# A change to a kernel

A Trainium2 kernel in raw Bass. Each change is traced through the code before it is run; then its result is given, and at the end why.

## The inputs

From the reference program:

~~~python
D_MODEL = 2048
BATCH = 1
SEQ = 256
DEPTH = 1
MEM_LEN = 256
RWKV_HEADS = 16
RWKV_HEAD_DIM = 64
RWKV_WIDTH = RWKV_HEADS * RWKV_HEAD_DIM
ATT_Q_HEADS = 16
ATT_KV_HEADS = 4
ATT_HEAD_DIM = 64
ATT_WIDTH = ATT_Q_HEADS * ATT_HEAD_DIM
ATT_KV_WIDTH = ATT_KV_HEADS * ATT_HEAD_DIM
MIX_WIDTH = RWKV_WIDTH + ATT_WIDTH
WINDOW = 128
BLOCK = 128
DECAY_RANK = 96
ICLR_RANK = 96
VRES_RANK = 64
GATE_RANK = 256
GN_EPS = 64e-5
RWKV_COLS = 3 * RWKV_WIDTH + 2 * DECAY_RANK + 2 * ICLR_RANK + GATE_RANK
IN_COLS = RWKV_COLS + ATT_WIDTH + 2 * ATT_KV_WIDTH
N_BUCKETS = 32
MAX_DISTANCE = 128
XATT_HEADS = 4
XATT_HEAD_DIM = 128
XATT_WIDTH = XATT_HEADS * XATT_HEAD_DIM
N_GROUPS = 4
EXPERTS_PER_GROUP = 8
TOP_K = 2
D_EXPERT = 512
EPS = 1e-6
NEG_INF = -1e30
kernel_name = "hymba_rwkv7_swa_hmoe_encoder"
~~~

The reference program's inputs, by name, type and shape:

~~~text
x: float32 [1, 256, 2048]
mem: float32 [1, 256, 2048]
w_in: float32 [1, 2048, 5248]
shift_prev: float32 [1, 3712]
shift_next: float32 [1, 3712]
decay_w0: float32 [1, 2, 1024]
decay_w2: float32 [1, 2, 96, 1024]
iclr_a0: float32 [1, 2, 1024]
iclr_a2: float32 [1, 2, 96, 1024]
gate_w2: float32 [1, 256, 1024]
vres_v0: float32 [0, 1024]
vres_w1: float32 [0, 1024, 64]
vres_w2: float32 [0, 64, 1024]
k_k: float32 [1, 1024]
k_a: float32 [1, 1024]
r_k: float32 [1, 1024]
ln_x_gain: float32 [1, 1024]
ln_x_bias: float32 [1, 1024]
att_sink: float32 [1, 16]
att_out_gain: float32 [1, 1024]
rel_bias_table: float32 [32, 16]
w_out: float32 [1, 2048, 2048]
norm_mix: float32 [1, 2048]
norm_xatt: float32 [1, 2048]
mem_norm: float32 [1, 2048]
xatt_wq: float32 [1, 2048, 512]
xatt_wk: float32 [1, 2048, 512]
xatt_wv: float32 [1, 2048, 512]
xatt_wo: float32 [1, 512, 2048]
norm_moe: float32 [1, 2048]
router_coarse_w: float32 [1, 2048, 4]
router_coarse_b: float32 [1, 4]
router_fine_w: float32 [1, 2048, 32]
router_fine_b: float32 [1, 4, 8]
expert_w_gate: float32 [1, 4, 8, 2048, 512]
expert_w_up: float32 [1, 4, 8, 2048, 512]
expert_w_down: float32 [1, 4, 8, 512, 2048]
final_norm: float32 [2048]
~~~

## The kernel

This version passes the check below. Parts that the changes do not touch are left out, as marked.

~~~python
import math
from contextlib import ExitStack
import numpy as np
import concourse.bass as bass
from concourse import mybir
F32 = mybir.dt.float32
I32 = mybir.dt.int32
ALU = mybir.AluOpType
ACT = mybir.ActivationFunctionType
AX = mybir.AxisListType
ds = bass.ds
P = 128
D, T, TB = 2048, 256, 2
KD = D // P
C = 1024
CT = C // P
DR = 96
CH = 64
NCH = T // CH
AH = 16
BAND = 3 * P
# ... lines 22 to 24 left out
EPS, GN_EPS = 1e-6, 64e-5
# ... lines 26 to 62 left out
    def add(self, ins):
        ins.then_inc(self.sem, 1)
        self.n += 1
# ... lines 66 to 71 left out
        self.before = self.base + self.n
# ... lines 73 to 80 left out
def encoder(nc, a, out):
    with ExitStack() as ctx:
# ... lines 83 to 94 left out
        gg = sb("gg", [P, CT, T])
# ... lines 96 to 98 left out
        dprm = sb("dprm", [P, 40])
        st = sb("st", [P, 64])
        exps = sb("exps", [P, 32])
        warm = sb("warm", [P, 1])[:]
        ps = ctx.enter_context(nc.psum_tensor("ps", [P, 8, 512], F32))
# ... lines 104 to 123 left out
        bias = late[:, 0:4 * BAND].rearrange("p (i e j) -> p i e j", i=2, e=2)
        prob = late[:, 1536:2560].rearrange("p (i e j) -> p i e j", i=2, e=2)
        probT = late[:, 2560:3584].rearrange("p (i e b q) -> p i e b q", i=2, e=2, b=2)
        yaT = hnT[:, CT:KD, :]
        Vtok = hnT[:, 0:CT, :].rearrange("p c t -> p (c t)").rearrange("p (b n) -> p b n", b=2)
# ... lines 129 to 154 left out
        Yp, DEV, VAR, DSQ, BNS = (nrm_[:, i] for i in range(5))
        ew = tokAf[:, 0:4096].rearrange("p (i t) -> p i t", t=T)
        (KKR, SQ, CS0, CS1, Q0, Q1, QA, E_R0, E_B0, E_A0, E_R1, E_B1, E_A1, KD0, KD1, BON) = range(16)
# ... lines 158 to 199 left out
        RA = RC + 640
        stream = [(w_in[:, :, RC:RC + 384], 384), (w_in[:, :, RC + 384:RC + 640], 256), (w_in[:, :, RA + C:RA + C + F], F)]
        stream += [(w_in[:, :, RA + F * n:RA + F * n + F], F) for n in range(2)]
        stream += [(w_in[:, :, F * n:F * n + F], F) for n in range(6)]
        stream += [(w_out[:, :, F * n:F * n + F], F) for n in range(4)]
        stream += [(a[n].rearrange("(k p) n -> p k n", p=P), F) for n in ("xatt_wk", "xatt_wv", "xatt_wq")]
        stream += [(a["xatt_wo"].rearrange("(k p) n -> p k n", p=P), D)]
        where = [0, 1, 2] + [(n + 1) % 2 for n in range(3, 11)] + [(n + 1) % 3 for n in range(11, 19)]
        uses = [where[:n + 1].count(where[n]) for n in range(19)]
        static = [where.count(s) for s in range(3)]
        pieces = [8 if n in (3, 4) else 1 for n in range(19)]
        arrived = [16 * sum(pieces[m] for m in range(n + 1) if where[m] == where[n]) for n in range(19)]
        begun = [max(arrived[n] for n in range(19) if where[n] == s) for s in range(3)]
        L_OUT, L_K, L_V, L_Q, L_O = 11, 15, 16, 17, 18
        landed = [sem(f"landed{s}") for s in range(3)]
# ... lines 215 to 221 stand in the diff
        rw_mu rw_dsq rw_var rw_out op_mm op_add xk_mm xk_ev xs_mm xs_max xs_exp xs_p xs_tr xs_trev xo_mm xo_ev
        xw_mm xw_add r_wr r_rows r_tr r_ev r_evv r_mm r_m r_pos r_posok r_oh r_ohv r_tab r_tabok r_cnt r_cntv
        m_gate m_sil m_up m_hg m_tr m_xe m_htr m_hT m_dn m_ya m_yv r_oht r_ohtok r_vals r_pick fin_a comb added w_part gate_rest fin_o pool_step""".split()
        S = {n: sem(n) for n in names}
        PLACE = (ring[:, 2, :], ring[:, 0, :], rest[:, 0:SLOT], ring[:, 1, :])
        PLACE_SEM = (landed[2], landed[0], S["landed_b"], landed[1])
        PLACE_BASE = (begun[2], begun[0], 0, begun[1])
        KA = (SLOT - 5120) // F
        def in_k(m):
            return PLACE[m % 4].rearrange("p (k n) -> p k n", n=F)
        def in_d(m):
            return PLACE[m % 4].rearrange("p (k n) -> p k n", n=D)
        block = ctx.enter_context(nc.Block())
        def rows(eng, part, done="par_in"):
            def by(v, n):
# ... lines 237 to 249 left out
        def _(sp):
# ... lines 251 to 254 left out
            for n in range(19):
# ... lines 256 to 265 left out
                if n == 12:
                    sp.wait_ge(S["rw_yp"], CT)
# ... lines 268 to 356 left out
                quad(q, 4 * q)
            quad(NE // 4 - 1, NE - 4, ends=True)
            with sp.If(blocks > 1):
                with sp.Fori(1, blocks) as b:
                    quad(0, b * NE, begins=True)
                    with sp.Fori(1, NE // 4 - 1) as q:
                        quad(q, b * NE + 4 * q)
                    quad(NE // 4 - 1, b * NE + (NE - 4), ends=True)
            ov = out.rearrange("(b p) d -> p b d", p=P)
            for b in range(TB):
                for n, done in ((0, "fin_a"), (1, "fin_o")):
                    q = slice(D // 2 * n, D // 2 * n + D // 2)
                    sp.wait_ge(S[done], 2 * b + 2)
                    sp.dma_start(ov[:, b, q], tokA[:, b, q]).then_inc(S["out_done"], 16)
            sp.wait_ge(S["out_done"], 16 * 4)
        @block.gpsimd
        def _(pool):
            pool.memset(warm, 1.0)
            pool.memset(praw[:, :, :], 0.0).then_inc(S["zeroed"], 1)
            pool.memset(raw[:, :, 0:1], 0.0)
            pool.memset(raw[:, :, T + 1:T + 2], 0.0).then_inc(S["zeroed"], 1)
            pool.memset(exps[:, 0:8], 0.0)
            rows(pool, 2, "par_in_pool")
            pool.wait_ge(S["hn_done"], 1)
            pool.memset(tokAf[:, 2048:3072], 0.0).then_inc(S["zeroed"], 1)
            pool.wait_ge(used[2], 1)
            for dst, src in ((bucket, a["bucket"]), (relT, a["rel_bias_table"]), (band, a["band"])):
                pool.dma_start(dst, src).then_inc(S["rel_in"], 16)
            pool.dma_start(sinkb, bass.AP(tensor=a["att_sink"].tensor, offset=0, ap=[[0, P], [1, AH]])).then_inc(S["rel_in"], 16)
            pool.wait_ge(S["rel_ok"], 1)
            pool.dma_start(wrel.ap(), relw).then_inc(S["wrel_out"], 16)
            pool.wait_ge(S["wrel_out"], 16)
            for jq in range(8):
                if jq >= 2:
                    pool.wait_ge(S["sc_sum"], 2 * jq - 2)
                toep = bass.AP(tensor=wrel, offset=512 * (8 * (jq // 4) + jq % 4), ap=[[1, P], [4 * 512, 2], [1, BAND]])
                pool.dma_start(bias[:, jq % 2], toep).then_inc(S[f"bias_in{jq % 2}"], 16)
# ... lines 394 to 396 left out
            eye = cst[:, IC:IC + CH].unsqueeze(1).broadcast_to([P, 2, CH])
            for n in range(4 * CT):
                pool.wait_ge(S["rw_mask"], n + 1)
                pool.tensor_tensor(PRN[1][:, n % 4, :, 1, :], GB[:, n % 4, :, 0, :], eye, ALU.add).then_inc(S["rw_r1"], 1)
            pool.wait_ge(S["rw_tte"], 4 * CT)
            pool.dma_start(tokA[:], a["x"].rearrange("(b p) d -> p b d", p=P)).then_inc(S["x2_in"], 16)
            pool.dma_start(memtok, a["mem"].rearrange("(b p) d -> p b d", p=P)).then_inc(S["mem_in"], 16)
            pool.wait_ge(S["hn_tr"], 16)
# ... lines 405 to 444 left out
        def _(act):
# ... lines 446 to 449 left out
            A(warm, warm, ACT.Sqrt)
            def squares(n, ready, value):
                src, junk = NORMS[n][0], NORMS[n][1]
                act.wait_ge(ready, value)
                for b in range(TB):
                    A(junk[:, b, :], src[:, b, :], ACT.Square, accum_out=stat(n, 0)[:, b:b + 1]).then_inc(S["sq_done"], 1)
            def std(n, turn_):
                act.wait_ge(S["var_done"], turn_)
                A(stat(n, 2), stat(n, 1), ACT.Sqrt).then_inc(S["std_done"], 1)
            def turned(n):
                dst, g = NORMS[n][3], NORMS[n][4]
                for k in range(2, KD, 4):
                    act.wait_ge(S["hn_tr"], KD // 2 * n + k // 2 + 1)
                    for c in (k, k + 1):
                        src = ps[:, k // 2, T * (c % 2):T * (c % 2) + T]
                        ins = A(dst[:, c, :], src, ACT.Copy, scale=prm[:, g + c:g + c + 1])
                    ins.then_inc(S["hn_ev_a"], 1)
            for b in range(TB):
                act.wait_ge(S[f"x_in{b}"], 16)
                A(tokB[:, b, :], tokA[:, b, :], ACT.Square, accum_out=stat(0, 0)[:, b:b + 1]).then_inc(S["sq_done"], 1)
                act.wait_ge(S["first_var"], b + 1)
                A(stat(0, 2)[:, b:b + 1], stat(0, 1)[:, b:b + 1], ACT.Sqrt).then_inc(S["first_std"], 1)
            act.wait_ge(S["prm_ok"], 1)
            turned(0)
            def tile_raw(m, n, rows_):
                act.wait_ge(S["tile_mm"], m + 1)
                if n >= 2:
                    act.wait_ge(S["tile_sh"], n - 1)
                A(raw[0:rows_, n % 2, 1:T + 1], ps[0:rows_, m % 2, 0:T], ACT.Copy).then_inc(S["tile_ev"], 1)
            def lora_out(c):
                act.wait_ge(S["lora_mm"], c + 1)
                for z in range(2):
                    A(sw[:, z, c, :], ps[:, 2 + z, 0:T], ACT.Sigmoid, bias=prm[:, P_W0 + 8 * z + c:P_W0 + 8 * z + c + 1])
                    A(aa[:, z, c, :], ps[:, 4 + z, 0:T], ACT.Sigmoid, bias=prm[:, P_A0 + 8 * z + c:P_A0 + 8 * z + c + 1])
# ... lines 484 to 487 left out
            act.wait_ge(S["tile_sh"], 5)
            A(lact[0:64, 0:3, :], lact[0:64, 0:3, :], ACT.Tanh).then_inc(S["lora_act"], 1)
            A(lact[:, 3:5, :], lact[:, 3:5, :], ACT.Sigmoid).then_inc(S["lora_act"], 1)
            act.wait_ge(S["zeroed"], 3)
            for m in range(6, 18):
                act.wait_ge(S["tile_mm"], m)
                src = ps[:, (m - 1) % 2, 0:T]
                if m < 8:
                    A(kx[0:64, m - 6, 0, :], src[0:64], ACT.Copy)
                    A(kx[64:128, m - 6, 1, :], src[64:128], ACT.Copy).then_inc(S["tile_ev"], 1)
                elif m < 10:
                    A(vtok[:, m - 8, :], src, ACT.Copy).then_inc(S["tile_ev"], 1)
                else:
                    A(qT[:, m - 10, :], src, ACT.Copy).then_inc(S["tile_ev"], 1)
                if m > 10:
                    lora_out(m - 11)
            lora_out(CT - 1)
            def pt_out(i):
                act.wait_ge(S["pt_tr"], i + 1)
                if i >= 2:
                    act.wait_ge(S["o_mm"], i - 1)
                A(probT[:, i % 2].rearrange("p e b q -> p (e b q)"), ps[:, 6 + i % 2, :], ACT.Copy).then_inc(S["pt_ev"], 1)
            def exp_scores(i):
                jq, qb = i // 2, i % 2
                act.wait_ge(S["sc_max"], i + 1)
                for e in range(2):
                    h = 8 * (jq // 4) + jq % 4 + 4 * e
                    ins = A(prob[:, i % 2, e, :], prob[:, i % 2, e, :], ACT.Exp, bias=negm[:, qb, h:h + 1],
                            accum_out=den[:, qb, h:h + 1])
                ins.then_inc(S["pr_done"], 1)
            gam = exps[:, 0:8]
            def exponential(p, n, now=False):
                if n == 0:
# ... lines 521 to 527 stand in the diff
                    A(gam[:, q], exps[:, 16:19] if n == 3 else exps[:, 28:31], ACT.Exp, scale=-C0).then_inc(S["rw_exp"], 1)
                elif n < 8:
                    to, of, sign = ((E_R0, Q0, -1), (E_B0, Q0, 1), (E_A0, QA, -1), None, (E_R1, Q1, -1), (E_B1, Q1, 1), (E_A1, CS1, 1))[n]
# ... lines 531 to 540 stand in the diff
                    pt_out(j - 1)
                if j < 16:
                    exp_scores(j)
                if j == 17:
                    act.wait_ge(S["sc_sum"], 17)
                    A(skt, skt, ACT.Exp).then_inc(S["ya_sq"], 1)
                if j == 18:
                    act.wait_ge(S["ya_done"], 18)
                    for b in range(TB):
                        A(yajunk[:, b, :], ya[:, b, :], ACT.Square, accum_out=stat(4, 0)[:, b:b + 1]).then_inc(S["ya_sq"], 1)
                if j == 20:
                    for n in range(8):
                        exponential(0, n, now=True)
                    std(4, 1)
                if j == 21:
                    key_norm(0)
            for c in range(CT):
                act.wait_ge(S["ya_tr"], c // 2 * 2 + 2)
                A(yaT[:, c, :], ps[:, 2 + c // 2, T * (c % 2):T * (c % 2) + T], ACT.Copy,
                  scale=prm[:, P_AG + c:P_AG + c + 1]).then_inc(S["ya_ev"], 1)
            def pair_(p, first, last, next_):
                if first:
                    act.wait_ge(S["zeroed"], 4)
# ... lines 564 to 570 stand in the diff
                    A(NB[:, g], ps[:, 2 * g, P:F], ACT.Copy).then_inc(S["rw_x0ev"], 1)
                for n in range(24):
                    l, g = n // 4, n % 4
                    if n == 7:
                        continue
                    act.wait_ge(S["rw_pt"], 24 * p + n + 1)
# ... lines 577 to 602 stand in the diff
                pair_(i + 1, False, False, True)
            pair_(CT - 2, False, False, False)
            pair_(CT - 1, False, True, False)
            head_std(CT - 1)
            squares(1, S["mem_in"], 16)
            std(1, 2)
            turned(1)
            squares(2, S["op_add"], 8)
            std(2, 3)
            for f in range(4):
                act.wait_ge(S["xk_mm"], f + 1)
                A(kxT[:, f, :], ps[:, f, 0:T], ACT.Copy).then_inc(S["xk_ev"], 1)
            for b in range(TB):
                act.wait_ge(S["xk_mm"], 5 + b)
                A(vx[:, b, :], ps[:, 4 + b, :], ACT.Copy).then_inc(S["xk_ev"], 1)
            turned(2)
            def queries(f):
                act.wait_ge(S["xk_mm"], 7 + f)
                A(qxT[:, f, :], ps[:, f % 2, 0:T], ACT.Copy).then_inc(S["xk_ev"], 1)
            def exp_head(h):
                act.wait_ge(S["xs_max"], h + 1)
                for b in range(TB):
                    k = 2 * h + b
                    A(xp[:, h, b, :], ps[:, 2 + h % 2, T * b:T * b + T], ACT.Exp, bias=exps[:, 8 + k:9 + k], scale=XD ** -0.5,
# ... lines 627 to 645 left out
            A(warm, warm, ACT.Sqrt)
            def row_squares(n):
                q, b = n // 2, n % 2
                act.wait_ge(S["xw_add"], n + 1)
                act.wait_ge(S["sq_done"], 6 + n)
                A(row_junk, tokA[:, b, F * q:F * q + F], ACT.Square, accum_out=sqp[:, 4 * b + q:4 * b + q + 1]).then_inc(S["sq_done"], 1)
# ... lines 652 to 665 left out
            act.wait_ge(S["var_done"], 5)
            A(stat(3, 2), stat(3, 1), ACT.Sqrt).then_inc(S["std_done"], 2)
# ... lines 668 to 670 left out
            ac.link(A(rt[:, 100:108].rearrange("p (b n) -> p b n", b=2), rt[:, 100:108].rearrange("p (b n) -> p b n", b=2), ACT.Exp))
            A(rt[:, 108:110], rt[:, 108:110], ACT.Exp).then_inc(S["r_oh"], 1)
            act.wait_ge(S["r_cntv"], 1)
            blocks = act.value_load(nblk[0:1, 0:1], min_val=1, max_val=T // CAP)
            with act.Fori(0, blocks) as b:
# ... lines 676 to 693 left out
                def job(d, i, first=False, last=False):
                    e = 2 * d + i
                    j = b * NE + e
                    if first:
                        table(d)
                        act.wait_ge(S["r_tabok"], b * (NE // 2) + 1)
                        A(warm, warm, ACT.Silu)
# ... lines 701 to 705 left out
                    A(sil, ps[:, 0, 0:T], ACT.Silu, scale=tab[:, ds(e, 1), 2]).then_inc(S["m_sil"], 1)
# ... lines 707 to 709 left out
                    if last:
                        A(warm, warm, ACT.Sqrt)
# ... lines 712 to 719 left out
                job(0, 0, first=True)
# ... lines 721 to 726 left out
            for i, (n, t, h) in enumerate(FIN):
# ... lines 728 to 730 left out
                square(i, n, t, h).then_inc(S["sq_done"], 1)
                if i == 6:
                    act.wait_ge(S["var_done"], 6)
                    A(stat(5, 2)[:, 0:1], stat(5, 1)[:, 0:1], ACT.Sqrt).then_inc(S["std_done"], 1)
            act.wait_ge(S["var_done"], 7)
            A(stat(5, 2)[:, 1:2], stat(5, 1)[:, 1:2], ACT.Sqrt).then_inc(S["std_done"], 1)
            act.wait_ge(S["var_done"], 9)
            for t in range(TB):
                for h in range(2):
                    A(fin_part(t, h, 0), gained[:, t, F * h:F * h + F], ACT.Copy, scale=stat(5, 2)[:, t:t + 1]).then_inc(S["fin_a"], 1)
        @block.vector
        def _(dve):
# ... lines 743 to 745 left out
            def rstd(n, width, eps, turn_):
                V.tensor_scalar(stat(n, 1), stat(n, 0), 1.0 / width, eps, ALU.mult, ALU.add).then_inc(S["var_done"], 1)
                dve.wait_ge(S["std_done"], turn_)
                dc.link(V.reciprocal(stat(n, 2), stat(n, 2)))
            def normed(n):
                src, _, dst, _, _ = NORMS[n]
                dve.wait_ge(S["sq_done"], 2 * n + 2)
                rstd(n, D, EPS, n + 1)
                for b in range(TB):
# ... lines 755 to 757 left out
                    else:
                        ins.then_inc(S["hn_done"], 1)
            vals = rt[:, 516:708].rearrange("p (b e v) -> p b e v", b=2, e=NE)
            def block_rstd(n, b, turn_):
                one = slice(b, b + 1)
                V.tensor_scalar(stat(n, 1)[:, one], stat(n, 0)[:, one], 1.0 / D, EPS, ALU.mult, ALU.add).then_inc(S["var_done"], 1)
                dve.wait_ge(S["std_done"], turn_)
                dc.link(V.reciprocal(stat(n, 2)[:, one], stat(n, 2)[:, one]))
            def turned(n):
                dst, g = NORMS[n][3], NORMS[n][4]
                for k in range(0, KD, 4):
                    dve.wait_ge(S["hn_tr"], KD // 2 * n + k // 2 + 1)
# ... lines 770 to 772 left out
                    ins.then_inc(S["hn_ev_v"], 1)
            for b in range(TB):
                one = slice(b, b + 1)
                dve.wait_ge(S["sq_done"], b + 1)
                V.tensor_scalar(stat(0, 1)[:, one], stat(0, 0)[:, one], 1.0 / D, EPS, ALU.mult, ALU.add).then_inc(S["first_var"], 1)
                dve.wait_ge(S["first_std"], b + 1)
                dc.link(V.reciprocal(stat(0, 2)[:, one], stat(0, 2)[:, one]))
                V.tensor_scalar(tokB[:, b, :], tokA[:, b, :], stat(0, 2)[:, one], None, ALU.mult).then_inc(S[("first_hn", "hn_done")[b]], 1)
# ... lines 781 to 790 left out
            dc.link(V.tensor_tensor(dprm[:, 0:30], prm[:, P_SP:P_SP + 30], prm[:, P_SN:P_SN + 30], ALU.add))
            dc.link(V.tensor_scalar(dprm[:, 0:30], dprm[:, 0:30], -1.0, 1.0, ALU.mult, ALU.add))
            dc.link(V.tensor_scalar(dprm[:, 30:38], prm[:, P_KA:P_KA + 8], -1.0, 1.0, ALU.mult, ALU.add))
            def shift(m, n, dst, col, rows_, scratch):
                dve.wait_ge(S["tile_ev"], m + 1)
                r, o = raw[0:rows_, n % 2], scratch[0:rows_, n % 2]
                dc.link(V.tensor_scalar(o, r[:, 1:T + 1], dprm[0:rows_, col:col + 1], None, ALU.mult))
                dc.link(V.scalar_tensor_tensor(o, r[:, 0:T], prm[0:rows_, P_SP + col:P_SP + col + 1], o, ALU.mult, ALU.add))
                V.scalar_tensor_tensor(dst, r[:, 2:T + 2], prm[0:rows_, P_SN + col:P_SN + col + 1], o, ALU.mult, ALU.add).then_inc(S["tile_sh"], 1)
            dve.wait_ge(S["hn_done"], 1)
# ... lines 801 to 810 left out
            def biased(i):
# ... lines 812 to 821 left out
                keys = slice(last, last - T if last >= T else None, -1)
                V.scalar_tensor_tensor(pr, ps[:, 4 + i % 2, :].rearrange("p (e j) -> p e j", e=2), 0.125,
                                       bias[:, jq % 2, :, keys], ALU.mult, ALU.add).then_inc(S["sc_sum"], 1)
# ... lines 825 to 830 left out
            dve.wait_ge(S["lora_ev"], CT)
# ... lines 832 to 839 left out
            V.tensor_tensor(skt, negm, sinkb.unsqueeze(1).broadcast_to([P, 2, AH]), ALU.add).then_inc(S["sc_sum"], 1)
# ... lines 841 to 843 left out
            dc.link(V.reciprocal(den, den))
            dve.wait_ge(S["ya_done"], 16)
            for b in range(TB):
                y4 = ya[:, b, :].rearrange("p (h n) -> p h n", n=64)
                V.tensor_tensor(y4, y4, den[:, b, :].unsqueeze(2).broadcast_to([P, AH, 64]), ALU.mult).then_inc(S["ya_done"], 1)
            gam, gam_now = exps[:, 0:8], exps[:, 8:16]
# ... lines 850 to 857 left out
            def keys(p):
                dc.link(V.tensor_scalar(ew[:, KKR], tile_of(rkv, p + 8), of(P_KK, p), None, ALU.mult))
                V.tensor_tensor(ew[:, SQ], ew[:, KKR], ew[:, KKR], ALU.mult).then_inc(S["rw_sq"], 1)
            def sums(p, z):
                dc.add(V.tensor_tensor_scan(ew[:, CS0 + z], cst[:, SM:SM + T], tile_of(sw[:, z], p), 0.0, ALU.mult, ALU.add))
            def middles():
                dc.sync()
                for z in range(2):
                    dc.add(V.tensor_scalar(th[:, 4 * z:4 * z + 4], ew[:, CS0 + z, CH - 1::CH], 0.5, None, ALU.mult))
            def about():
                dc.sync()
                for z in range(2):
                    thb = th[:, 4 * z:4 * z + 4].unsqueeze(2).broadcast_to([P, NCH, CH])
                    q = ew[:, (Q0, CS1)[z]].rearrange("p (c t) -> p c t", c=NCH)
                    dc.add(V.tensor_tensor(q, ew[:, CS0 + z].rearrange("p (c t) -> p c t", c=NCH), thb, ALU.subtract))
                dc.add(V.tensor_tensor(exps[:, 16:19], th[:, 0:3], th[:, 1:4], ALU.add))
                dc.add(V.tensor_tensor(exps[:, 28:31], th[:, 4:7], th[:, 5:8], ALU.add))
            def before(p):
                dc.sync()
                dc.add(V.tensor_tensor(ew[:, QA], ew[:, Q0], tile_of(sw[:, 0], p), ALU.subtract))
                V.tensor_tensor(ew[:, Q1], tile_of(sw[:, 1], p), ew[:, CS1], ALU.subtract).then_inc(S["rw_q"], 1)
            def scaled_keys(p, part):
                dc.sync()
                for z in range(2):
                    if part == 0:
                        dc.add(V.tensor_scalar(ew[:, KD0 + z], tile_of(aa[:, z], p), of(P_KA, p), dprm[:, ds(p + 30, 1)], ALU.mult, ALU.add))
                    else:
                        dc.add(V.tensor_tensor(ew[:, KD0 + z], ew[:, KD0 + z], tile_of(rkv, p + 8), ALU.mult))
            def bonus_terms(p):
                dc.sync()
                dc.link(V.tensor_tensor(ew[:, BON], ew[:, KD0], ew[:, KD1], ALU.add))
                V.scalar_tensor_tensor(ew[:, BON], ew[:, BON], of(P_RK, p), tile_of(rkv, p), ALU.mult, ALU.mult).then_inc(S["rw_bonus_in"], 1)
            def square_sums(src):
                V.tensor_scalar(ew[:, SQ], src, 1e-24, None, ALU.max).then_inc(S["rw_n2e"], 1)
            def bonus(p, src):
# ... lines 893 to 899 stand in the diff
            def products_ar(p, z):
                dve.wait_ge(S["rw_exp"], 2 * p + z + 1)
                dc.sync()
                er, ea = (E_R0, E_A0) if z == 0 else (E_R1, E_A1)
                dc.add(V.scalar_tensor_tensor(AR[:, z, 0, :], ew[:, KKR], -1.0, ew[:, ea], ALU.mult, ALU.mult))
                dc.add(V.tensor_tensor(AR[:, z, 1, :], tile_of(rkv, p), ew[:, er], ALU.mult))
            def products_bk(p, z):
                eb = E_B0 if z == 0 else E_B1
                dc.add(V.tensor_tensor(BT[:, z, :], ew[:, KKR], ew[:, eb], ALU.mult))
# ... lines 909 to 915 stand in the diff
                    if z == 1 and m == 1 and signal:
                        ins.then_inc(S["rw_prep"], 1)
                    else:
                        dc.add(ins)
            def deviation(p, src):
                dve.wait_ge(S["rw_yp"], p + 1)
                dc.link(V.scalar_tensor_tensor(DEV, src, -1.0 / 64, Yp, ALU.mult, ALU.add))
                V.tensor_tensor(DSQ, DEV, DEV, ALU.mult).then_inc(S["rw_dsq"], 1)
            def variance(src):
# ... lines 925 to 931 stand in the diff
                dc.add(V.tensor_scalar(DEV, DEV, of(P_LG, p), of(P_LB, p), ALU.mult, ALU.add))
            def gated(p):
                dc.sync()
                dc.link(V.tensor_tensor(DEV, DEV, BNS, ALU.add))
                V.tensor_tensor(tile_of(gg, p), DEV, tile_of(gg, p), ALU.mult).then_inc(S["rw_out"], 1)
            def quotients(p):
                dve.wait_ge(S["rw_exp"], 2 * p)
                for z in range(2):
                    sums(p, z)
                middles()
                about()
                before(p)
            def mask(p, g):
                z = g // 2
                mk = cst[:, MK + P * z:MK + P * z + P].unsqueeze(1).unsqueeze(1).broadcast_to([P, 2, 2, P])
                dve.wait_ge(S["rw_gram"], 4 * p + g + 1)
                V.tensor_tensor(GG[:, g].rearrange("p e i m t -> p e i (m t)"),
                                ps[:, 2 * g:2 * g + 2, 0:T].rearrange("p e (i n) -> p e i n", i=2), mk, ALU.mult).then_inc(S["rw_mask"], 1)
            def pair_(p, first, last, next_):
                for g in range(3):
                    mask(p, g)
                dve.wait_ge(S["rw_sums"], p + 1)
                if not first:
                    deviation(p - 1, ps[:, 6, T:2 * T])
                if not last:
                    square_sums(ps[:, 7, T:2 * T])
                mask(p, 3)
                dc.add(V.tensor_copy(RH.rearrange("p (z b) t -> p z (b t)", z=2), AR[:, :, 1, :]))
                if not last:
                    for part in range(2):
                        scaled_keys(p + 1, part)
                if next_:
                    quotients(p + 2)
                dve.wait_ge(S["rw_pt"], 24 * p + 8)
# ... lines 966 to 985 stand in the diff
                    if g == 3 and not last:
                        bonus(p + 1, ps[:, 5, T:2 * T])
                    rh = RH[:, g, :].rearrange("p (c t) -> p c t", c=2)
                    dc.add(V.tensor_tensor(rh, rh, ps[:, 2 * g:2 * g + 2, P:P + CH], ALU.add))
                    c = 1 - b
                    V.scalar_tensor_tensor(TT[:, g, :], cst[:, IC:IC + CH], gam_now[:, 4 * z + 1 + b:4 * z + 2 + b],
                                           ps[:, 2 * g + c, 0:CH], ALU.mult, ALU.add).then_inc(S["rw_tte"], 1)
                if not last:
                    dve.wait_ge(S["rw_tte"], 4 * p + 4)
# ... lines 995 to 1012 stand in the diff
                sums(0, z)
            middles()
            about()
            before(0)
            projected(20)
            dve.wait_ge(S["ya_sq"], 3)
            rstd(4, C, EPS, 1)
            for b in range(TB):
                V.tensor_scalar(ya[:, b, :], ya[:, b, :], stat(4, 2)[:, b:b + 1], None, ALU.mult).then_inc(S["ya_hn"], 1)
            projected(21)
            dve.wait_ge(S["rw_n2"], 1)
            square_sums(ps[:, 7, 0:T])
            for part in range(2):
                scaled_keys(0, part)
            bonus_terms(0)
            projected(22)
            key_norms(0)
            unit_keys()
            for z in range(2):
                products_ar(0, z)
                products_bk(0, z)
            dc.sync()
            V.tensor_copy(gam_now, gam).then_inc(S["rw_gnow"], 1)
            dve.wait_ge(S["rw_gnow"], 1)
            for z in range(2):
                products_out(z, signal=False)
            dve.wait_ge(S["rw_bon"], 1)
            bonus(0, ps[:, 7, 0:T])
            dc.sync()
            dve.sem_inc(S["rw_prep"], 1)
            projected(23)
            for n in range(4):
                dve.wait_ge(S["v_tr"], n + 1)
                V.tensor_copy(Vtok[:, n % 2, F * (n // 2):F * (n // 2) + F], ps[:, 6 + n % 2, :]).then_inc(S["v_ev"], 1)
# ... lines 1047 to 1053 stand in the diff
                dc.leave(PER, CT - 3)
            pair_(CT - 2, False, False, False)
            pair_(CT - 1, False, True, False)
            dve.wait_ge(S["rw_mu"], 1)
            deviation(CT - 1, ps[:, 7, 0:T])
            dve.wait_ge(S["rw_var"], 1)
            variance(ps[:, 7, T:2 * T])
            inverse_std(CT - 1)
            normed_head(CT - 1)
            gated(CT - 1)
            normed(1)
            dve.wait_ge(S["x2_in"], 16)
            for n in range(8):
                b, q = n % 2, slice(F * (n // 2), F * (n // 2) + F)
                dve.wait_ge(S["op_mm"], n + 1)
                V.tensor_tensor(tokA[:, b, q], tokA[:, b, q], ps[:, n, :], ALU.add).then_inc(S["op_add"], 1)
            turned(1)
            normed(2)
            turned(2)
            for h in range(XH):
                dve.wait_ge(S["xs_mm"], h + 1)
                m_ = exps[:, 8 + 2 * h:10 + 2 * h]
                dc.link(V.tensor_reduce(m_, ps[:, 2 + h % 2, :].rearrange("p (b m) -> p b m", b=2), AX.X, ALU.max))
                V.tensor_scalar(m_, m_, -XD ** -0.5, None, ALU.mult).then_inc(S["xs_max"], 1)
                dve.wait_ge(S["xs_exp"], 2 * h + 2)
                dn = exps[:, 16 + 2 * h:18 + 2 * h]
                dc.link(V.reciprocal(dn, dn))
# ... lines 1081 to 1084 left out
            def wide(x, n):
                return x.broadcast_to([P, 2, n])
            lg = rs(0, NR)
            def row_rstd():
                dve.wait_ge(S["sq_done"], 14)
                dc.link(V.tensor_reduce(stat(3, 0), sqp.rearrange("p (b q) -> p b q", b=2), AX.X, ALU.add))
                V.tensor_scalar(stat(3, 1), stat(3, 0), 1.0 / D, EPS, ALU.mult, ALU.add).then_inc(S["var_done"], 2)
                dve.wait_ge(S["std_done"], 5)
                dc.link(V.reciprocal(stat(3, 2), stat(3, 2)))
# ... lines 1094 to 1097 left out
            gains = prm[:, P_MOE:P_MOE + KD].unsqueeze(2).broadcast_to([P, KD, NR])
# ... lines 1099 to 1113 left out
            def ranks(x, n, pairs, out_):
                over = [P, 2, n, n]
                mine, other = x.unsqueeze(3).broadcast_to(over), x.unsqueeze(2).broadcast_to(over)
# ... lines 1117 to 1130 left out
            for b in range(TB):
                dc.add(V.tensor_tensor(t4[:, b], fl[:, b], goh[:, b].unsqueeze(2).broadcast_to([P, NG, EPG]), ALU.mult))
# ... lines 1133 to 1139 left out
            for b in range(TB):
                ins = V.tensor_tensor(MM[:, b].rearrange("p (g x) -> p g x", g=NG),
                                      goh[:, b].unsqueeze(2).broadcast_to([P, NG, EPG]),
                                      both[:, b].unsqueeze(1).broadcast_to([P, NG, EPG]), ALU.mult)
# ... lines 1144 to 1165 left out
            def one_hot(t, d):
                pb = pos[:, t, ds(2 * d, 2)].unsqueeze(2).broadcast_to([P, 2, CAP])
                iota = cst[:, IO:IO + CAP].unsqueeze(1).broadcast_to([P, 2, CAP])
# ... lines 1169 to 1173 left out
            dc.link(V.tensor_tensor(cnt[:, 0:4], cnt[:, 4:5].broadcast_to([P, 4]), cst[:, TH:TH + 4], ALU.is_gt))
# ... lines 1175 to 1187 left out
            dc.link(V.reciprocal(w1, w1))
            dc.link(V.tensor_tensor(w1, w1, stat(3, 2).unsqueeze(2), ALU.mult))
            dc.link(V.tensor_tensor(w2, w1, ex, ALU.mult))
            M1, M2 = rs(260, NE), rs(324, NE)
            for b in range(TB):
                for m_, oh in ((M1, oh1), (M2, oh2)):
                    dc.add(V.tensor_tensor(m_[:, b].rearrange("p (g x) -> p g x", g=NG),
                                           goh[:, b].unsqueeze(2).broadcast_to([P, NG, EPG]),
                                           oh[:, b].unsqueeze(1).broadcast_to([P, NG, EPG]), ALU.mult))
            dc.sync()
            for b in range(TB):
                dc.add(V.tensor_copy(vals[:, b, :, 0], cst[:, TV + b:TV + b + 1].broadcast_to([P, NE])))
                dc.add(V.tensor_scalar(t32[:, b], M2[:, b], w2[:, b], None, ALU.mult))
                dc.add(V.tensor_copy(vals[:, b, :, 2], stat(3, 2)[:, b:b + 1].broadcast_to([P, NE])))
# ... lines 1202 to 1208 left out
            def x_out(duo):
                gains = gain_moe[:, :].unsqueeze(2).broadcast_to([P, KD, 2 * CAP])
# ... lines 1211 to 1216 left out
            with dve.Fori(0, blocks) as b:
# ... lines 1218 to 1223 left out
                def job(d, i, first=False, last=False):
# ... lines 1225 to 1237 left out
                    if not first and not last:
# ... lines 1239 to 1244 left out
                    if not first and not last:
# ... lines 1246 to 1269 left out
                job(0, 0, first=True)
# ... lines 1271 to 1278 left out
            def last_var(t, squares):
                dve.wait_ge(S["sq_done"], squares)
                dc.link(V.tensor_reduce(stat(5, 0)[:, t:t + 1], sqp[:, 4 * t:4 * t + 4], AX.X, ALU.add))
                V.tensor_scalar(stat(5, 1)[:, t:t + 1], stat(5, 0)[:, t:t + 1], 1.0 / D, EPS, ALU.mult, ALU.add).then_inc(S["var_done"], 1)
            def last_rstd(t):
                dve.wait_ge(S["std_done"], 6 + t)
                V.reciprocal(stat(5, 2)[:, t:t + 1], stat(5, 2)[:, t:t + 1]).then_inc(S["var_done"], 1)
                dve.wait_ge(S["var_done"], 8 + t)
# ... lines 1287 to 1295 left out
        def _(pe):
# ... lines 1297 to 1306 left out
            def turn(n):
                src = NORMS[n][2]
                for k in range(KD):
# ... lines 1310 to 1312 left out
                    if k % 2:
                        ins.then_inc(S["hn_tr"], 1)
            def landing(n):
                pe.wait_ge(landed[where[n]], arrived[n])
            for b in range(TB):
                pe.wait_ge(S[("first_hn", "hn_done")[b]], 1)
                for k in range(KD):
# ... lines 1320 to 1323 left out
                    if b and k % 2:
                        ins.then_inc(S["hn_tr"], 1)
            def tile(m, w):
                rows_ = w(0)
                if m >= 2:
                    pe.wait_ge(S["tile_ev"], m - 1)
                for k in range(KD):
                    lhs = w(1, k)
                    if m == 0 and k % 2 == 0:
                        pe.wait_ge(S[("hn_ev_v", "hn_ev_a")[k // 2 % 2]], k // 4 + 1)
                    ins = mm(ps[0:rows_, m % 2, 0:T], lhs, hnT[:, k, :], start=k == 0, stop=k == KD - 1)
                ins.then_inc(S["tile_mm"], 1)
# ... lines 1336 to 1338 left out
            def leave(s, m):
                pe.wait_ge(S["tile_mm"], m)
                pe.sem_inc(used[s], 1)
            def lora_up(c):
                if c == 0:
                    pe.wait_ge(S["lora_in"], 48)
                    pe.wait_ge(S["lora_act"], 2)
# ... lines 1346 to 1367 left out
            for b in range(TB):
                pe.wait_ge(S["tile_ev"], 6 + b)
                for k in range(KD):
                    ins = mm(ps[:, 1 - b, 0:T], hnT[:, k, P * b:P * b + P], slot_k(2)[:, k, T:2 * T], start=k == 0, stop=k == KD - 1)
                ins.then_inc(S["tile_mm"], 1)
            leave(2, 9)
            for i in range(CT):
# ... lines 1375 to 1385 left out
            lora_up(CT - 1)
# ... lines 1387 to 1411 left out
            for j in range(24):
# ... lines 1413 to 1418 left out
                if j == 0:
                    pe.wait_ge(S["lora_ev"], CT)
# ... lines 1421 to 1426 left out
                if j == 20:
                    pe.wait_ge(S["rw_sq"], 1)
                    mm(ps[:, 7, 0:T], ones2, ew[:, SQ], start=True, stop=True).then_inc(S["rw_n2"], 1)
                if j == 22:
                    pe.wait_ge(S["rw_bonus_in"], 1)
                    mm(ps[:, 7, 0:T], ones2, ew[:, BON], start=True, stop=True).then_inc(S["rw_bon"], 1)
            pe.wait_ge(S["ya_done"], 18)
            pe.wait_ge(S["ya_hn"], 2)
            for c in range(CT):
# ... lines 1436 to 1439 left out
            def v_turn(n):
# ... lines 1441 to 1443 left out
                else:
                    pe.wait_ge(S["v_ev"], n - 1)
                    pe.wait_ge(S["tile_sh"], 29)
# ... lines 1447 to 1453 left out
            def pair_(p, first, last):
                pe.wait_ge(S["rw_prep"], p + 1)
                for g in range(4):
                    z, b = g // 2, g % 2
                    if g == 0 and first:
                        pe.wait_ge(S["tile_ev"], 41)
                    if g in (1, 2) and first:
                        pe.wait_ge(S["ya_ev"], 4 * g)
                    if g == 3 and first:
                        pe.wait_ge(S["v_ev"], 4)
                    if g == 0 and not first:
                        pe.wait_ge(S["rw_y0e"], p)
                    if g == 2 and not first:
# ... lines 1467 to 1474 left out
                if not first:
                    ins = mm(ps[:, 6, T:2 * T], ones2, Yp, start=True, stop=True)
                if not last:
                    pe.wait_ge(S["rw_sq"], p + 2)
                    ins = mm(ps[:, 7, T:2 * T], ones2, ew[:, SQ], start=True, stop=True)
# ... lines 1480 to 1504 left out
                for n in range(24):
# ... lines 1506 to 1517 left out
                    if n == 11:
                        pe.wait_ge(S["rw_pv"], p + 1)
# ... lines 1520 to 1532 left out
                    if n == 7 and not first:
# ... lines 1534 to 1541 left out
                for g in range(4):
# ... lines 1543 to 1552 left out
                    if g == 2 and not last:
                        pe.wait_ge(S["rw_bonus_in"], p + 2)
                        ins = mm(ps[:, 5, T:2 * T], ones2, ew[:, BON], start=True, stop=True)
                    ins.then_inc(S["rw_rh"], 1)
                for b in range(TB):
                    pe.wait_ge(S["rw_tte"], 4 * p + b + 1)
# ... lines 1559 to 1569 left out
                pe.wait_ge(S["rw_tte"], 4 * p + 4)
# ... lines 1571 to 1613 left out
            for p in range(CT):
                pair_(p, p == 0, p == CT - 1)
            pe.wait_ge(S["rw_yp"], CT)
            mm(ps[:, 7, 0:T], ones2, Yp, start=True, stop=True).then_inc(S["rw_mu"], 1)
            order = [k for k in range(KD) if k != CT - 1] + [CT - 1]
            for n in range(8):
# ... lines 1620 to 1622 left out
                for k in order:
                    if n == 0 and k == CT:
                        pe.wait_ge(S["rw_dsq"], CT)
                        mm(ps[:, 7, T:2 * T], ones2, DSQ, start=True, stop=True).then_inc(S["rw_var"], 1)
                    if n == 0 and k == CT - 1:
                        pe.wait_ge(S["rw_out"], CT)
                    lhs = (gg[:, k, P * b:P * b + P] if k < CT else yaT[:, k - CT, P * b:P * b + P])
                    ins = mm(ps[:, n, :], lhs, slot_k(s)[:, k, :], start=k == 0, stop=k == CT - 1)
# ... lines 1631 to 1635 left out
            pe.wait_ge(S["hn_done"], 2)
            turn(1)
            pe.wait_ge(S["hn_ev_a"], 8)
            pe.wait_ge(S["hn_ev_v"], 8)
# ... lines 1640 to 1657 left out
            pe.wait_ge(S["hn_done"], 3)
            turn(2)
            pe.wait_ge(S["hn_ev_a"], 12)
            pe.wait_ge(S["hn_ev_v"], 12)
# ... lines 1662 to 1821 left out
            with pe.Fori(0, blocks) as b:
                def job(quad, r, first=False, last=False):
# ... lines 1824 to 1835 left out
                    pe.wait_ge(S["added"], 8 * j + 8 if first else 8 * j)
                    if first:
# ... lines 1838 to 1860 left out
                    for q in range(4):
# ... lines 1862 to 1868 left out
                        if first and q < 3:
# ... lines 1870 to 1876 left out
                    if not first and not last:
# ... lines 1878 to 1881 left out
                    pe.wait_ge(S["r_tabok"], duo + 1 if first or i == 0 or last else duo + 2)
# ... lines 1883 to 1887 left out
                    if not first and not last:
# ... lines 1889 to 1895 left out
                    for n in range(2):
                        if last and n == 0:
                            pe.wait_ge(S["dn_lo"], 16 * b + 64)
                        if n == 1 and not first and not last:
# ... lines 1900 to 1928 left out
                for r in range(4):
                    job(0, r, first=r == 0)
# ... lines 1931 to 1956 left out
~~~

## The check

Each version is built for the chip and then run in the instruction-level simulator with its race detector on. The run must end, and the outputs must be finite and agree with the reference within bounds. A version can fail by a data race, a semaphore race, a deadlock, NaN or inf, wrong values, a read of memory that it has not written, or a refusal by the build. The simulator fills memory that was never written with NaN and refuses most reads of bytes that still belong to an earlier tile. The race detector takes semaphore waits and drains, with what follows from them, as order. Queue order serves between TensorE's matmuls and transposes, except in the row-tile case below; on another engine it does not order a compute instruction's write after an earlier compute instruction's read, whatever the distance. It also counts as data races, when nothing orders them, two engines on one PSUM bank and 32-partition quadrant, reads included; two matmuls from different row tiles of one tiling mode into one bank and quadrant; and two Pool instructions in which different Q7 cores both read or both write the same 16 partitions, the cores being counted from each operand's start partition. A wait on an engine's compute instruction covers its earlier compute instructions. Most reads of SBUF or PSUM bytes last written under another tensor's name are refused, padding included.

## Change 1, to the kernel above

~~~diff
--- before.py
+++ after.py
@@ -215,7 +215,7 @@
         used = [sem(f"used{s}") for s in range(3)]
         names = """x_in0 x_in1 first_var first_std first_hn cst_in par_in par_in_pool lora_in rel_in wrel_out bias_in0 bias_in1 x2_in mem_in gain_in route_in
         gathered h_out landed_b up_rest dn_lo dn_hi out_done zeroed prm_tr prm_ok dve_chain dve_chain2 act_chain
-        sq_done var_done std_done rw_nrm rw_vare rw_std hn_done hn_tr hn_ev_a hn_ev_v tile_mm tile_ev tile_sh lora_act
+        sq_done var_done std_done rw_nrm rw_lnk rw_lnv rw_vare rw_std hn_done hn_tr hn_ev_a hn_ev_v tile_mm tile_ev tile_sh lora_act
         lora_mm lora_ev v_tr v_ev rel_mm rel_ok sc_mm sc_sum sc_max pr_done pt_tr pt_ev o_mm ya_done ya_sq ya_hn
         ya_tr ya_ev rw_sq rw_n2 rw_bonus_in rw_bon rw_q rw_exp rw_prep rw_n2e rw_y0e rw_gram rw_mask rw_gnow rw_v0 rw_sums rw_pv rw_kv rw_x0
         rw_x0ev rw_pt rw_pte rw_rh rw_tte rw_r1 rw_xf rw_xe rw_y0 rw_s rw_se rw_ys rw_yp
@@ -521,7 +521,7 @@
                     act.wait_ge(S["rw_q"], p + 1)
                 if n == 3 and not now:
                     act.wait_ge(S["rw_gnow"], p)
-                if n == 4 and not now:
+                if n == 0 and not now:
                     act.wait_ge(S["rw_prep"], p)
                 if n in (3, 7):
                     q = slice(0, 3) if n == 3 else slice(5, 8)
@@ -531,10 +531,14 @@
                     A(ew[:, to], ew[:, of], ACT.Exp, scale=sign * C0)
             def key_norm(p):
                 act.wait_ge(S["rw_n2e"], p + 1)
-                A(ew[:, SQ], ew[:, SQ], ACT.Sqrt).then_inc(S["rw_nrm"], 1)
+                A(ew[:, SQ], ew[:, SQ], ACT.Ln).then_inc(S["rw_lnk"], 1)
+                act.wait_ge(S["rw_lnk"], p + 1)
+                A(ew[:, SQ], ew[:, SQ], ACT.Exp, scale=-0.5).then_inc(S["rw_nrm"], 1)
             def head_std(p):
                 act.wait_ge(S["rw_vare"], p + 1)
-                A(VAR, VAR, ACT.Sqrt).then_inc(S["rw_std"], 1)
+                A(VAR, VAR, ACT.Ln).then_inc(S["rw_lnv"], 1)
+                act.wait_ge(S["rw_lnv"], p + 1)
+                A(VAR, VAR, ACT.Exp, scale=-0.5).then_inc(S["rw_std"], 1)
             for j in range(24):
                 tile_raw(17 + j, 5 + j, P)
                 if 1 <= j <= 16:
@@ -564,7 +568,7 @@
                     for n in range(8):
                         exponential(1, n)
                 if not last:
-                    A(warm, warm, ACT.Sqrt)
+                    key_norm(p + 1)
                 for g in range(4):
                     act.wait_ge(S["rw_x0"], 4 * p + g + 1)
                     A(XB[:, g], ps[:, 2 * g:2 * g + 2, 0:P], ACT.Copy)
@@ -577,26 +581,18 @@
                     k = (slice(0, 3, 2), slice(0, 3), slice(0, 3), slice(0, 3), slice(1, 3), slice(1, 2))[l]
                     got = ps[:, 2 * g:2 * g + 2, 0:3 * CH].rearrange("p e (k n) -> p e k n", k=3)
                     A(PRN[(l + 1) % 2][:, g, :, k], got[:, :, k], ACT.Copy).then_inc(S["rw_pte"], 1)
-                    if n == 9:
-                        if not first:
-                            head_std(p - 1)
-                        if not last:
-                            key_norm(p + 1)
+                    if n == 9 and not first:
+                        head_std(p - 1)
                 for g in range(4):
                     act.wait_ge(S["rw_xf"], 4 * p + g + 1)
                     A(X[:, g].rearrange("p m e n -> p e m n"), ps[:, 2 * g:2 * g + 2, 0:P].rearrange("p e (m n) -> p e m n", m=2),
                       ACT.Copy).then_inc(S["rw_xe"], 1)
-                if next_:
-                    A(warm, warm, ACT.Exp)
-                    act.wait_ge(S["rw_tte"], 4 * p + 1)
-                    for n in range(3):
-                        exponential(p + 2, n)
                 for i in range(3):
                     for z in range(2):
                         act.wait_ge(S["rw_s"], 6 * p + 2 * i + z + 1)
                         A(SS[:, z, i % 2, :], ps[:, S_BANK[i % 2] + 2 * z, T:T + CH], ACT.Copy).then_inc(S["rw_se"], 1)
                 if next_:
-                    for n in range(3, 8):
+                    for n in range(8):
                         exponential(p + 2, n)
             pair_(0, True, False, True)
             with act.Fori(0, CT - 3) as i:
@@ -893,7 +889,6 @@
                 dc.add(V.tensor_tensor(ew[:, BON], src, tile_of(rkv, p + 16), ALU.mult))
             def key_norms(p):
                 dve.wait_ge(S["rw_nrm"], p + 1)
-                dc.add(V.reciprocal(ew[:, SQ], ew[:, SQ]))
             def unit_keys():
                 dc.sync()
                 dc.add(V.tensor_tensor(ew[:, KKR], ew[:, KKR], ew[:, SQ], ALU.mult))
@@ -909,7 +904,7 @@
                 dc.link(V.tensor_tensor(KT[:, z, :], ew[:, KD0 + z], ew[:, eb], ALU.mult))
                 dc.link(V.tensor_tensor(BT[:, z, :], BT[:, z, :], tile_of(aa[:, z], p), ALU.mult))
             def products_out(z, signal=True):
-                gb = (gam, gam_now)[z][:, 4 * z:4 * z + 4].unsqueeze(2).broadcast_to([P, NCH, CH])
+                gb = gam[:, 4 * z:4 * z + 4].unsqueeze(2).broadcast_to([P, NCH, CH])
                 for m, src in ((0, BT), (1, KT)):
                     ins = V.tensor_tensor(BKh[:, m, z, :].rearrange("p (c t) -> p c t", c=NCH),
                                           src[:, z, :].rearrange("p (c t) -> p c t", c=NCH), gb, ALU.mult)
@@ -925,7 +920,6 @@
                 V.tensor_scalar(VAR, src, 1.0 / 64, GN_EPS, ALU.mult, ALU.add).then_inc(S["rw_vare"], 1)
             def inverse_std(p):
                 dve.wait_ge(S["rw_std"], p + 1)
-                dc.add(V.reciprocal(VAR, VAR))
             def normed_head(p):
                 dc.sync()
                 dc.link(V.tensor_tensor(DEV, DEV, VAR, ALU.mult))
@@ -966,20 +960,23 @@
                 if not first:
                     variance(ps[:, 7, T:2 * T])
                 V.tensor_copy(PRN[0][:, 3].rearrange("p e k n -> p e (k n)"), ps[:, 6:8, 0:3 * CH]).then_inc(S["rw_pv"], 1)
+                if not last:
+                    key_norms(p + 1)
+                    unit_keys()
+                    products_ar(p + 1, 0)
+                    products_bk(p + 1, 0)
+                    products_out(0)
                 if not first:
                     inverse_std(p - 1)
                     normed_head(p - 1)
-                if not last:
-                    key_norms(p + 1)
-                if not first:
                     gated(p - 1)
                 dc.add(V.tensor_copy(BNS, ew[:, BON]))
                 if not last:
-                    unit_keys()
                     bonus_terms(p + 1)
-                    products_ar(p + 1, 0)
-                    products_bk(p + 1, 0)
-                    products_out(0)
+                    products_ar(p + 1, 1)
+                    products_bk(p + 1, 1)
+                    products_out(1)
+                dve.wait_ge(S["rw_gnow"], p + 1)
                 for g in range(4):
                     z, b = g // 2, g % 2
                     dve.wait_ge(S["rw_rh"], 4 * p + g + 1)
@@ -995,18 +992,13 @@
                     V.tensor_copy(gam_now, gam).then_inc(S["rw_gnow"], 1)
                 dve.wait_ge(S["rw_y0"], 2 * p + 2)
                 V.tensor_copy(Yp.rearrange("p (c t) -> p c t", c=NCH), ps[:, 0:4, T:T + CH]).then_inc(S["rw_y0e"], 1)
-                if not last:
-                    dve.wait_ge(S["rw_gnow"], p + 2)
-                    products_ar(p + 1, 1)
-                    products_bk(p + 1, 1)
-                    products_out(1)
+                if next_:
+                    keys(p + 2)
                 dc.sync()
                 dve.wait_ge(S["rw_y0e"], p + 1)
                 dve.wait_ge(S["rw_ys"], 6 * p + 6)
                 dc.link(V.tensor_tensor(Yp[:, CH:T], Yp[:, CH:T], ps[:, 5, T + CH:2 * T], ALU.add))
                 V.tensor_tensor(Yp[:, 0:T - CH], Yp[:, 0:T - CH], ps[:, 7, T:2 * T - CH], ALU.add).then_inc(S["rw_yp"], 1)
-                if next_:
-                    keys(p + 2)
             projected(19)
             keys(0)
             for z in range(2):
@@ -1047,7 +1039,7 @@
             keys(1)
             quotients(1)
             pair_(0, True, False, True)
-            PER = 43
+            PER = 41
             with dve.Fori(0, CT - 3) as i:
                 dc.enter(i, PER)
                 pair_(i + 1, False, False, True)
~~~

### Trace

1. The diff, hunk by hunk.
 - Names: adds semaphores `rw_lnk` and `rw_lnv`.
 - ACT `exponential`: the `rw_prep` wait moves from n == 4 to n == 0.
 - ACT `key_norm` and `head_std`: Sqrt becomes Ln, a wait, then Exp with scale -0.5, in place on `ew[:, SQ]` and `VAR`.
 - ACT pair: `key_norm(p + 1)` moves from n == 9 to the head of the pair. All eight `exponential(p + 2, n)` now follow the `SS` loop, and the `rw_tte` 4p+1 wait goes.
 - DVE: both reciprocals go, and `products_out` reads `gam` for both z.
 - DVE pair: key and z = 0 products come before `inverse_std`. The z = 1 products move up before the `rw_rh` loop. `rw_gnow` is awaited at p+1 there, and `keys(p + 2)` moves before the `Yp` adds.
 - `PER` goes from 43 to 41.

2. Ln/Exp arithmetic. `square_sums` clamps with `1e-24, None, ALU.max`, so ln is at least about -55.3 and exp(27.6) is about 1e12, finite. `VAR` receives `1.0 / 64, GN_EPS`, so its argument is positive apart from rounding. exp(-0.5 ln x) is 1/sqrt(x), which is what Sqrt and reciprocal gave together. The Trainium skill's ScalarE page defines ACTIVATE as func(scale*in+bias), so scale -0.5 is legal.

3. Is the in-place RAW between Ln and Exp ordered? `act.wait_ge(S["rw_lnk"], p + 1)` follows the increment. Calls are key_norm(0) at j == 21 (value 1), key_norm(1) in pair 0 (value 2), up to key_norm(7) in pair 6 (value 8). head_std(0) runs in pair 1 and waits for 1; head_std(7) after the last pair waits for 8. One writer, monotone, so no semaphore race. DVE reads after `rw_nrm` or `rw_std`, incremented by the Exp, which replaces the dropped `dc.add` reciprocals.

4. Chain count per loop trip. deviation 1, RH copy 1, scaled_keys 4, quotients 9 (sums 2, middles 2, about 4, before 1), normed_head 2, gated 1, BNS 1, unit_keys 1: 20. z = 0 products: ar 2, bk 3, out 2: 27. z = 1: 2 + 3 + 1: 33. bonus_terms 1, bonus 1, RH adds 4, Yp link 1, keys link 1: 41. This equals `PER = 41`.

5. Does ACT's earlier `key_norm(p + 1)` make a cycle? It waits for `rw_n2e` p+2. DVE raises that after masks 0..2, `rw_sums` p+1 and `deviation(p - 1)`. `rw_sums` comes from PE after the grams and, by `pe.wait_ge(S["rw_sq"], p + 2)`, needs keys(p+1). For p = 0, `keys(1)` precedes `pair_(0, ...)`. For p = 1, `keys(2)` is in pair 0. The evacuations ACT does afterwards in this pair (`rw_x0ev`, `rw_pte`) serve PE work printed after the sums. ACT work of the previous pair is already issued. No printed cycle.

6. Does `exponential(p + 2)` block? n = 0 needs `rw_q` p+3, from quotients(p+2) early in DVE pair p, and `rw_prep` p+2, now from `products_out(1)` mid-pair. n = 3 needs `rw_gnow` p+2, from the copy after `rw_tte` 4p+4. None depends on ACT work after the `SS` loop. In pair 0, exponential(1) needs `rw_prep` 1 and `rw_gnow` 1, both given before DVE enters pair 0. The last pairs pass `next_` False.

7. E slots. Old z = 0 exponentials were held by `rw_tte` 4p+1, now removed. The readers of all E slots for p+1 are `products_ar` and `products_bk`, and both z precede the instruction that raises `rw_prep` to p+2. A wait on it covers the earlier DVE reads. The Q slots are rewritten by quotients(p+3) only after `rw_exp` 2p+6, which is after n = 7 of pair p+2.

8. `gam` and `gam_now`. In pair p, `products_out` wants pair p+1's gam. z = 0 waits `rw_exp` 2p+3 through `products_ar`, z = 1 waits 2p+4. ACT overwrites `gam` only at n = 3, behind `rw_gnow` p+2, so after those reads. `TT` wants pair p's values: `gam_now` holds them until the copy, which follows `rw_tte` 4p+4. The RAW on `gam_now` closes at `dve.wait_ge(S["rw_gnow"], p + 1)`. Copies number 1 + 7 = 8, so pair 7's wait for 8 is met.

9. DVE WAR. `products_ar` begins with `dc.sync()`, so the RH copy's read of `AR[:, :, 1, :]` is done before either z is overwritten. `gated(p - 1)` links its read of `BNS` before the copy from `BON`; `bonus_terms` syncs before rewriting `BON`. The KD slots are written before a sync and read by both z and by `bonus_terms`. For `keys(p + 2)`: KKR's last reads are in `products_ar(p + 1, 1)` and the first instruction of `products_bk(p + 1, 1)`, followed by two `dc.link`. SQ's readers are PE (done by `rw_sums`), ACT (done by `rw_nrm`) and `unit_keys` (passed by later syncs).

10. `rw_prep` p+2 now rises before the `Yp` copy. Can PE start the p+1 grams too soon? In pair p PE itself issues `pe.wait_ge(S["rw_tte"], 4 * p + 4)`, covering DVE's TT and RH reads and the bonus read of bank 5. At g = 0 of the next pair it waits `rw_y0e` at p+1 in this numbering, covering the reads of banks 0 to 3. The adds that read banks 5 and 7 came after the old `rw_prep` too, so that signal never ordered them; the deciding lines for g == 2 are left out.

11. Are `AR`, `BT`, `KT` and `BKh` still being read by PE in pair p when the products overwrite them? z = 1 used to be written after `rw_y0`; z = 0 after `rw_nrm`, which implied n = 9. Now both follow `rw_pt` 24p+8, that is PE's n = 7, and in pair 0 no `inverse_std` wait adds to it. All four grams, both z, precede that on PE. Four `rw_x0` outputs precede ACT's n loop and match the `XB` and `NB` evacuations for every g. `RH` is a copy of `AR[:, :, 1, :]` for both z, which serves the later rh stage. No printed line shows a later read of these buffers. PE's operands in the n loop and after are left out, so this stays the exposed spot.

12. PSUM. Bank 7's sums are read by `square_sums` exactly where they were, and `key_norm` touches SBUF only. No new PSUM access appears, and no new operand breaks an engine rule.

13. Weighing: semaphore values, chain count, E slots, gam and in-place ordering all close. The riskiest new access is the early overwrite of the z = 1 product buffers. It is supported by `dve.wait_ge(S["rw_pt"], 24 * p + 8)` with PE's grams before it and the RH copy synced. The forecast is a pass, with a data race on those buffers as the main alternative.

Verdict before the run: it passes the check (chance of passing: 71 in 100).

### Result

The version passed the check.

## Why change 1 passed

A near version failed with a data race:

~~~text
PsumBankConflict: PSUM bank conflict (core 0): PE WRITE(ps) and the earlier Activation READ(ps) both use PSUM bank 7, partitions 64-95, and nothing orders them: the earlier instruction is Activation instruction #254 and engine PE is only synchronized with Activation instructions through #251.
Prior Instruction I-1178 : ACT Activation wait:S[rw_pv]>=R[Activation_tmp_1175] out=[dt.float32@tmp_set+512:[[2064, 128], [1, 256]]] in=[dt.float32@ps_set+3840:[[4096, 128], [1, 256]], dt.float32@dprm_set+38:[[40, 128], [1, 1]], 0.015625, 0] func=ActivationFunctionType.Ln  update:S[rw_lnv]++1
[cut]
~~~

From that version to this one (the hunks that bear on the fault; 4 others are left out):

~~~diff
--- before.py
+++ after.py
@@ -536,6 +535,7 @@
                 act.wait_ge(S["rw_lnk"], p + 1)
                 A(ew[:, SQ], ew[:, SQ], ACT.Exp, scale=-0.5).then_inc(S["rw_nrm"], 1)
-            def head_std(p, src):
-                A(VAR, src, ACT.Ln, scale=1.0 / 64, bias=dprm[:, 38:39]).then_inc(S["rw_lnv"], 1)
+            def head_std(p):
+                act.wait_ge(S["rw_vare"], p + 1)
+                A(VAR, VAR, ACT.Ln).then_inc(S["rw_lnv"], 1)
                 act.wait_ge(S["rw_lnv"], p + 1)
                 A(VAR, VAR, ACT.Exp, scale=-0.5).then_inc(S["rw_std"], 1)
@@ -583,6 +583,5 @@
                     A(PRN[(l + 1) % 2][:, g, :, k], got[:, :, k], ACT.Copy).then_inc(S["rw_pte"], 1)
                     if n == 9 and not first:
-                        act.wait_ge(S["rw_pv"], p + 1)
-                        head_std(p - 1, ps[:, 7, T:2 * T])
+                        head_std(p - 1)
                 for g in range(4):
                     act.wait_ge(S["rw_xf"], 4 * p + g + 1)
@@ -919,4 +917,6 @@
                 dc.link(V.scalar_tensor_tensor(DEV, src, -1.0 / 64, Yp, ALU.mult, ALU.add))
                 V.tensor_tensor(DSQ, DEV, DEV, ALU.mult).then_inc(S["rw_dsq"], 1)
+            def variance(src):
+                V.tensor_scalar(VAR, src, 1.0 / 64, GN_EPS, ALU.mult, ALU.add).then_inc(S["rw_vare"], 1)
             def inverse_std(p):
                 dve.wait_ge(S["rw_std"], p + 1)
@@ -958,4 +958,6 @@
                     quotients(p + 2)
                 dve.wait_ge(S["rw_pt"], 24 * p + 8)
+                if not first:
+                    variance(ps[:, 7, T:2 * T])
                 V.tensor_copy(PRN[0][:, 3].rearrange("p e k n -> p e (k n)"), ps[:, 6:8, 0:3 * CH]).then_inc(S["rw_pv"], 1)
                 if not last:
~~~

The easiest place to break was PSUM bank 7 in the middle of a pair, because rewriting `head_std` as Ln then Exp makes it tempting to take the Ln straight from PSUM. Change 1 does not: DVE's `variance` still reads `ps[:, 7, T:2 * T]`, and `head_std` reads only `VAR` in SBUF after `rw_vare`.

On DVE, `variance(ps[:, 7, T:2 * T])` precedes the `PRN[0]` copy that raises `rw_pv`. PE issues `pe.wait_ge(S["rw_pv"], p + 1)` at n == 11. By the check's rule a wait on a compute instruction covers that engine's earlier compute instructions, so the one wait covers both DVE reads of bank 7.

The near version removed `variance` and put the read on ACT: `head_std(p - 1, ps[:, 7, T:2 * T])`, itself behind `act.wait_ge(S["rw_pv"], p + 1)`. The same `rw_pv` then released both PE and ACT. The message names Activation instruction #254, the Ln with `wait:S[rw_pv]`, and says PE is synchronized only through #251. The PE write is likely n == 11: for g = 3 the results stand in banks 6 and 7. The message and the check decide the case; the Trainium skill's PSUM page calls such a collision a hardware error. A simulator pass settles nothing about the chip.

The trace in hindsight. The forecast was right. One detail of step 8 is wrong: ACT overwrites `gam` not only at n = 3 but also at n = 7, where `q` is `slice(5, 8)`. That write comes after n = 3 on ACT and so behind the same `rw_gnow` wait, and the step's conclusion stands. 

Step 4's recount holds: 20 + 7 + 6 + 8 = 41, matching `PER = 41`. Step 12 comes nearest: "No new PSUM access appears" is true, but it never traced `variance` or PE's `rw_pv` wait, which keep bank 7 safe. Step 13 placed the main risk on the z = 1 product buffers instead.

Steps 10 and 11 rested partly on left-out lines: PE's wait at g == 2, and PE's operands in the n loop and later. The run reported no race on the product buffers, on banks 5 and 7, or from the earlier `rw_prep`, so those doubts are settled for the simulator.

To carry over. When a step that reads PSUM is split into new activations, check which engine now makes the PSUM read, and whether the semaphore that lets PE rewrite the bank is raised by that read, by a later compute instruction or drain of that engine, or by an engine that has waited for the read.
